# A change to a kernel

A Trainium2 kernel in raw Bass. Each change is traced through the code before it is run; then its result is given, and at the end why.

## The inputs

From the reference program:

~~~python
D_MODEL = 1024
BATCH = 1
SEQ = 1024
DEPTH = 2
N_MIXERS = 2
N_POOL_LAYERS = (DEPTH + 1) // 2
N_MLSTM_LAYERS = DEPTH // 2
POOL_WINDOWS = (2, 4, 8, 16)
N_POOL_GROUPS = len(POOL_WINDOWS)
POOL_GROUP_DIM = D_MODEL // N_POOL_GROUPS
N_HEADS = 4
DV = D_MODEL // N_HEADS
DQK = DV // 2
CHUNK = 64
QK_W = N_HEADS * DQK
V_W = N_HEADS * DV
MLSTM_IN_W = 2 * QK_W + 2 * V_W + 2 * N_HEADS
D_FF = int(math.ceil(8 * D_MODEL / 3 / 256) * 256)
EPS = 1e-6
kernel_name = "hybrid_pool_mlstm_swiglu_trunk"
_drawn_inputs = setup_inputs
def setup_inputs(seed: int = 0) -> dict:
    key = jax.random.key(seed)
    ks = jax.random.split(key, 16)
    f32 = jnp.float32
    nrm = lambda k, shape, s: jax.random.normal(k, shape, f32) * s
    fgate_bias = jnp.linspace(3.0, 6.0, N_HEADS, dtype=f32)
    gate_bias = jnp.concatenate([
        nrm(ks[6], (N_MLSTM_LAYERS, N_HEADS), 0.1),
        fgate_bias[None, :] + nrm(ks[7], (N_MLSTM_LAYERS, N_HEADS), 0.1)], axis=-1)
    return {
        "x": nrm(ks[0], (BATCH, SEQ, D_MODEL), 1.0),
        "pool_norm": 1.0 + nrm(ks[1], (N_POOL_LAYERS, D_MODEL), 0.02),
        "pool_w": nrm(ks[2], (N_POOL_LAYERS, N_POOL_GROUPS, POOL_GROUP_DIM, POOL_GROUP_DIM), POOL_GROUP_DIM ** -0.5),
        "pool_scale": 0.5 + nrm(ks[3], (N_POOL_LAYERS, D_MODEL), 0.05),
        "mlstm_norm": 1.0 + nrm(ks[4], (N_MLSTM_LAYERS, D_MODEL), 0.02),
        "mlstm_w_in": nrm(ks[5], (N_MLSTM_LAYERS, D_MODEL, MLSTM_IN_W), D_MODEL ** -0.5),
        "mlstm_gate_bias": gate_bias,
        "mlstm_head_norm": 1.0 + nrm(ks[8], (N_MLSTM_LAYERS, V_W), 0.02),
        "mlstm_w_out": nrm(ks[9], (N_MLSTM_LAYERS, V_W, D_MODEL), V_W ** -0.5),
        "ffn_norm": 1.0 + nrm(ks[10], (DEPTH, D_MODEL), 0.02),
        "ffn_w_in": nrm(ks[11], (DEPTH, D_MODEL, 2 * D_FF), D_MODEL ** -0.5),
        "ffn_w_out": nrm(ks[12], (DEPTH, D_FF, D_MODEL), D_FF ** -0.5),
        "final_norm": 1.0 + nrm(ks[13], (D_MODEL,), 0.02),
    }
def setup_inputs(seed=0):
    import zlib
    import numpy as np
    out = dict(_drawn_inputs(seed))
    spreads = {}
    factors = {'pool_norm': 4.416, 'mlstm_norm': 3.206, 'mlstm_head_norm': 6.903, 'final_norm': 2.741}
    for name, (base, spread) in spreads.items():
        noise = np.random.default_rng([zlib.crc32(name.encode()), seed]).standard_normal(out[name].shape)
        drawn = base * np.exp(spread * noise) if base else spread * noise
        out[name] = __import__('jax').numpy.asarray(drawn.astype(out[name].dtype))
    for name, factor in factors.items():
        out[name] = (out[name] * factor).astype(out[name].dtype)
    return out
~~~

## The kernel

This version passes the check below. Parts that the changes do not touch are left out, as marked.

~~~python
import concourse.bass as bass
from concourse import mybir
from concourse.alu_op_type import AluOpType as ALU
F32 = mybir.dt.float32
F32R = mybir.dt.float32r
ACT = mybir.ActivationFunctionType
P = 128
D = 1024
NT = 1024
HALF = 512
KD = D // P
D_FF = 2816
NJ = D_FF // P
FFN_BLOCKS = [(0, 8), (8, 7), (15, 7)]
HEADS = 4
DQK = 128
DV = 256
QSCALE = DQK ** -0.5
CH = 128
NCH = NT // CH
EPS = 1e-6
TINY = 2.0e-38
NEG = -3.0e38
GROUPS = 4
LONGEST = 16
T_POOL = 0
T_FFN0 = 2
N_FFN = 2 * NJ + 3 * KD
T_GATE = T_FFN0 + N_FFN
T_QKV = T_GATE + 1
T_O = T_QKV + 16
T_OUT = T_O + 8
T_FFN1 = T_OUT + 8
T_END = T_FFN1 + N_FFN
G_POOL, G_SCALE, G_MLSTM, G_HEAD, G_FFN0, G_FFN1, G_FINAL = range(7)
def unit(n, half):
    return 2 * n + 12 + half
SEED = 4
GATE_STEPS = 12
N_CONSTS = 5 + 6 * GROUPS
def lagged(h, c, lag):
    return (h, c - lag, h * NCH + (c - lag)) if c >= lag else (h - 1, c - lag + NCH, h * NCH + (c - lag))
def chunk_ok(h, c, lag):
    return not isinstance(h, int) or 0 <= h * NCH + c - lag < HEADS * NCH
class Semaphores:
    pass
def made(i):
    return i + (SEED + 1)
def freed(i):
    return i + (SEED - 1)
def build(nc, x, pool_norm, pool_w, pool_scale, mlstm_norm, mlstm_w_in, mlstm_gate_bias, mlstm_head_norm,
          mlstm_w_out, ffn_norm, ffn_w_in, ffn_w_out, final_norm, out):
    h_spill = nc.dram_tensor("h_spill", [P, KD, NT], F32, kind="Internal").ap()
    rows_dram = nc.dram_tensor("rows_dram", [HEADS, 2, NT], F32, kind="Internal").ap()
    base = (nc.sbuf_base + 31) // 32 * 32
    arena_bytes = 212768
    nc.alloc_sbuf_tensor("arena", [P, arena_bytes // 4], F32)
    cursor = [base]
    def at(name, shape, dt, offset=None):
        size = 4
        for s in shape[1:]:
            size *= s
        if offset is None:
            offset = cursor[0]
            cursor[0] += (size + 31) // 32 * 32
            assert cursor[0] <= base + arena_bytes, (name, cursor[0] - base)
        return nc.alloc_sbuf_tensor_at(name, shape, dt, offset=offset)
# ... lines 68 to 82 left out
    minus_half = at("minus_half", [P, 1], F32)
    cols = at("cols", [P, 3, NCH, HEADS], F32)
    m_prev = at("m_prev", [P, NCH], F32)
    rstd_tok = at("rstd_tok", [P, KD], F32)
    o_tmp = cursor[0]
    R = at("R", [P, NT], F32)
# ... lines 89 to 120 left out
    def core(name, shape):
        t = at(name, shape, F32, cursor_core[0])
        size = 4
        for s in shape[1:]:
            size *= s
        cursor_core[0] += (size + 31) // 32 * 32
        assert cursor_core[0] <= base + arena_bytes
        return t
    bc = core("bc", [P, 4, 2, CH])
    stage = core("stage", [P, 2, 4, CH])
    kwv = core("kwv", [P, 2, CH + DV + 1])
    dmat = core("dmat", [P, 2, CH])
    smat = core("smat", [P, 2, CH])
    qs = core("qs", [P, 2, CH])
    state = core("state", [P, DV + 1])
    hn = core("hn", [P, 2, DV])
# ... lines 137 to 139 left out
    bank = [nc.alloc_psum_tensor(f"bank{i}", [P, HALF], F32) for i in range(8)]
    s = Semaphores()
    x_loaded = [nc.alloc_semaphore(f"x_loaded{t}") for t in range(KD)]
    s.gains_loaded = nc.alloc_semaphore("gains_loaded")
    s.bias_loaded = nc.alloc_semaphore("bias_loaded")
    s.gate_i_loaded = nc.alloc_semaphore("gate_i_loaded")
    s.raw_even = nc.alloc_semaphore("raw_even")
    s.raw_odd = nc.alloc_semaphore("raw_odd")
    s.w_hi = nc.alloc_semaphore("w_hi")
    s.w_ready = nc.alloc_semaphore("w_ready")
    s.unit_done = nc.alloc_semaphore("unit_done")
    s.unit_read = nc.alloc_semaphore("unit_read")
    s.consts = nc.alloc_semaphore("consts")
    s.gains_t = nc.alloc_semaphore("gains_t")
    s.gains_ready = nc.alloc_semaphore("gains_ready")
    s.xt_done = nc.alloc_semaphore("xt_done")
    s.xt_read = nc.alloc_semaphore("xt_read")
    s.x_ssq = nc.alloc_semaphore("x_ssq")
    s.x_var = nc.alloc_semaphore("x_var")
    s.x_rstd = nc.alloc_semaphore("x_rstd")
    s.xs_ready = nc.alloc_semaphore("xs_ready")
    s.pool_done = nc.alloc_semaphore("pool_done")
    s.sq_done = nc.alloc_semaphore("sq_done")
    s.acc_done = nc.alloc_semaphore("acc_done")
    s.acc_zeroed = nc.alloc_semaphore("acc_zeroed")
    s.stat_done = nc.alloc_semaphore("stat_done")
    s.var_ready = nc.alloc_semaphore("var_ready")
    s.sd_ready = nc.alloc_semaphore("sd_ready")
    s.rstd_ready = nc.alloc_semaphore("rstd_ready")
    s.pool_hi = nc.alloc_semaphore("pool_hi")
    s.pool_ready = nc.alloc_semaphore("pool_ready")
    s.x_hi = nc.alloc_semaphore("x_hi")
    s.x_ready = nc.alloc_semaphore("x_ready")
    s.silu_done = nc.alloc_semaphore("silu_done")
    s.silu_scaled = nc.alloc_semaphore("silu_scaled")
    s.act_hi = nc.alloc_semaphore("act_hi")
    s.a_ready = nc.alloc_semaphore("a_ready")
    s.spilled = nc.alloc_semaphore("spilled")
    s.h_back = nc.alloc_semaphore("h_back")
    s.rows_out = nc.alloc_semaphore("rows_out")
    s.gate_chain = nc.alloc_semaphore("gate_chain")
    s.gate_act = nc.alloc_semaphore("gate_act")
    s.rows_final = nc.alloc_semaphore("rows_final")
    s.cols_done = nc.alloc_semaphore("cols_done")
    s.cols_ready = nc.alloc_semaphore("cols_ready")
    s.o_sig = nc.alloc_semaphore("o_sig")
    s.o_ready = nc.alloc_semaphore("o_ready")
    s.staged = nc.alloc_semaphore("staged")
    s.tr_done = nc.alloc_semaphore("tr_done")
    s.kw_ready = nc.alloc_semaphore("kw_ready")
    s.v_ready = nc.alloc_semaphore("v_ready")
    s.factor_chain = nc.alloc_semaphore("factor_chain")
    s.den_ready = nc.alloc_semaphore("den_ready")
    s.bc0 = nc.alloc_semaphore("bc0")
    s.bc1 = nc.alloc_semaphore("bc1")
    s.bc2 = nc.alloc_semaphore("bc2")
    s.bc3 = nc.alloc_semaphore("bc3")
    s.z_ready = nc.alloc_semaphore("z_ready")
    s.d_ready = nc.alloc_semaphore("d_ready")
    s.st_done = nc.alloc_semaphore("st_done")
    s.s_ready = nc.alloc_semaphore("s_ready")
    s.qs_ready = nc.alloc_semaphore("qs_ready")
    s.num_done = nc.alloc_semaphore("num_done")
    s.cupd_done = nc.alloc_semaphore("cupd_done")
    s.c_updated = nc.alloc_semaphore("c_updated")
    s.ssq_ready = nc.alloc_semaphore("ssq_ready")
    s.rs_ready = nc.alloc_semaphore("rs_ready")
    s.hn_ready = nc.alloc_semaphore("hn_ready")
    s.ht_done = nc.alloc_semaphore("ht_done")
    s.y_ready = nc.alloc_semaphore("y_ready")
    s.y_hi = nc.alloc_semaphore("y_hi")
    s.y_lo = nc.alloc_semaphore("y_lo")
    s.core_consts = nc.alloc_semaphore("core_consts")
    s.waits_passed = nc.alloc_semaphore("waits_passed")
    s.fin_scaled = nc.alloc_semaphore("fin_scaled")
    s.var_tok = nc.alloc_semaphore("var_tok")
    s.sd_tok = nc.alloc_semaphore("sd_tok")
    s.rstd_tok_ready = nc.alloc_semaphore("rstd_tok_ready")
    s.ft_done = nc.alloc_semaphore("ft_done")
    s.ft_read_v = nc.alloc_semaphore("ft_read_v")
    s.ft_read_a = nc.alloc_semaphore("ft_read_a")
    s.out_even = nc.alloc_semaphore("out_even")
    s.out_odd = nc.alloc_semaphore("out_odd")
# ... lines 223 to 226 left out
    def blk3(ap):
        return ap.rearrange("p (a n) -> p a n", a=1)
    def one(t, c, cols_):
        return t[:, bass.ds(c, 1), cols_]
    w_in_view = [ffn_w_in[l].rearrange("(k p) m -> p k m", p=P) for l in range(2)]
    w_out_view = [ffn_w_out[l].rearrange("(k p) m -> p k m", p=P) for l in range(2)]
# ... lines 233 to 243 left out
    def _(sp):
# ... lines 245 to 258 left out
        def load(n, par, src, nb=KD):
            sp.wait_ge(s.w_ready, n - 1)
            sp.dma_start(wraw[:, par, 0:nb, :], src).then_inc(raw_loaded[par], 16)
        def ffn_loads(stage):
            l, n0, j0, nb, _, _ = stage
            with sp.Fori(0, nb) as j:
                for part in range(2):
                    load(n0 + part + 2 * j, (n0 + part) % 2,
                         w_in_view[l][:, :, bass.ds(j * P + (part * D_FF + j0 * P), P)])
            with sp.Fori(0, KD // 2) as c:
                for part in range(2):
                    load(n0 + 2 * nb + part + 2 * c, (n0 + part) % 2,
                         w_out_view[l][:, j0:j0 + nb, bass.ds(c * (2 * P) + part * P, P)], nb)
        for st in ffn_stages[:3]:
            ffn_loads(st)
# ... lines 274 to 280 left out
        def mix_loads(n0, c0, count):
            with sp.Fori(0, count // 2) as c:
                for part in range(2):
                    load(n0 + part + 2 * c, (n0 + part) % 2,
                         w_mix[:, :, bass.ds(c * (2 * P) + (c0 + part) * P, P)])
        mix_loads(T_QKV, 0, 16)
        sp.wait_ge(s.rows_final, 3)
# ... lines 288 to 293 left out
        with sp.Fori(0, HEADS) as h:
            for c in range(NCH):
                sp.wait_ge(s.c_updated, h * NCH + (c + 1))
                sp.dma_start(bc[:, c % 4, :, :],
                             rows_dram[bass.ds(h, 1), :, c * CH:(c + 1) * CH].to_broadcast([P, 2, CH])) \
                  .then_inc(bc_loaded[c % 4], 16)
        sp.wait_ge(s.staged, 2 * SEED + 2 * HEADS * NCH)
# ... lines 301 to 303 left out
        with sp.Fori(1, KD // 2) as c:
            for part in range(2):
                load(T_OUT + part + 2 * c, (T_OUT + part) % 2,
                     w_mix_out[:, :, bass.ds(c * (2 * P) + part * P, P)])
        for st in ffn_stages[3:]:
            ffn_loads(st)
# ... lines 310 to 316 left out
    def _(pool):
        g = nc.gpsimd
        for sem in (s.tr_done, s.z_ready, s.d_ready, s.st_done, s.s_ready, s.qs_ready, s.num_done, s.kw_ready,
                    s.v_ready, s.cupd_done, s.c_updated, s.hn_ready, s.ht_done, s.y_ready, s.y_hi, s.y_lo, s.ssq_ready,
                    s.den_ready, s.rs_ready):
            pool.sem_inc(sem, SEED)
        pool.sem_inc(s.staged, 2 * SEED)
        g.memset(ident[:, :], 0.0).then_inc(s.consts, 1)
        g.memset(ones[:, :], 1.0).then_inc(s.consts, 1)
        g.memset(causal[:, :], 0.0).then_inc(s.consts, 1)
        pool.wait_ge(s.consts, 3)
        g.affine_select(out=ident[:, :], in_=ident[:, :], compare_op=ALU.not_equal, fill=1.0, base=0,
                        pattern=[[-1, P]], channel_multiplier=1).then_inc(s.consts, 1)
# ... lines 330 to 334 left out
        for gr in range(GROUPS):
# ... lines 336 to 338 left out
            g.memset(win_prev[:, gr, :], 1.0 / win).then_inc(s.consts, 1)
        pool.wait_ge(s.consts, 5 + GROUPS)
        for gr in range(GROUPS):
            win = 2 << gr
            g.tensor_copy(win_first[:, gr, 0:win], inv_count[:, 0:win]).then_inc(s.consts, 1)
        pool.wait_ge(s.consts, 5 + 2 * GROUPS)
        for gr in range(GROUPS):
            win = 2 << gr
# ... lines 347 to 349 left out
            g.affine_select(out=win_prev[:, gr, :], in_=win_prev[:, gr, :], compare_op=ALU.is_ge, fill=0.0,
                            base=win - 1 - P, pattern=[[-1, LONGEST]], channel_multiplier=1).then_inc(s.consts, 1)
        pool.wait_ge(s.consts, 5 + 3 * GROUPS)
        for gr in range(GROUPS):
            win = 2 << gr
            for m in (win_main, win_first):
                last = g.affine_select(out=m[:, gr, :], in_=m[:, gr, :], compare_op=ALU.is_ge, fill=0.0,
                                       base=win - 1, pattern=[[-1, P]], channel_multiplier=1)
            last.then_inc(s.consts, 1)
        pool.wait_ge(s.consts, 5 + 4 * GROUPS)
        for gr in range(GROUPS):
            for m in (win_main, win_first):
                g.tensor_tensor(m[:, gr, :], m[:, gr, :], ident[:, :], ALU.subtract).then_inc(s.consts, 1)
        for t in range(KD):
            pool.wait_ge(s.x_var, t + 1)
            g.tensor_tensor(tok_stat[:, 1, t:t + 1], tok_stat[:, 0, t:t + 1], minus_half[:, :], ALU.pow) \
             .then_inc(s.x_rstd, 1)
        pool.wait_ge(s.o_ready, 16)
        for p in range(2):
            g.memset(kwv[:, p, CH + DV:CH + DV + 1], 1.0).then_inc(s.core_consts, 1)
        pool.wait_ge(s.core_consts, 2)
        def chunk_step(h, c):
            if chunk_ok(h, c, 0):
                i, tok = h * NCH + c, slice(c * CH, (c + 1) * CH)
                pool.wait_ge(s.st_done, freed(i))
                pool.wait_ge(s.qs_ready, freed(i))
                g.tensor_copy(stage[:, c % 2, 0:1, :], qkv[:, bass.ds(h, 1), tok])
                g.tensor_copy(stage[:, c % 2, 1:2, :], qkv[:, bass.ds(h + HEADS, 1), tok]).then_inc(s.staged, 1)
                g.tensor_copy(stage[:, c % 2, 2:4, :], qkv[:, bass.ds(h * 2 + 2 * HEADS, 2), tok]) \
                 .then_inc(s.staged, 1)
            if chunk_ok(h, c, 1):
                hh, cc, i = lagged(h, c, 1)
                ty = tiny[:, cc % 2, :]
                pool.wait_ge(s.den_ready, made(i))
                pool.wait_ge(s.ssq_ready, made(i))
                pool.wait_ge(s.hn_ready, freed(i))
                def link(step, ins):
                    ins.then_inc(s.factor_chain, 1)
                    pool.wait_ge(s.factor_chain, i * 5 + step)
                link(1, g.tensor_copy(ty[:, 7:8], cols[:, 2, cc, bass.ds(hh, 1)]))
                pool.sem_inc(s.waits_passed, 1)
                link(2, g.tensor_scalar(ty[:, 2:3], ty[:, 0:1], ty[:, 7:8], None, ALU.max))
                link(3, g.tensor_tensor(ty[:, 3:4], ty[:, 2:3], ty[:, 2:3], ALU.mult))
                pool.sem_inc(s.waits_passed, 1)
                link(4, g.tensor_scalar(ty[:, 4:5], ty[:, 3:4], EPS, TINY, ALU.mult, ALU.add))
                link(5, g.tensor_tensor(ty[:, 5:6], ty[:, 1:2], ty[:, 4:5], ALU.add))
                g.tensor_tensor(ty[:, 6:7], ty[:, 5:6], minus_half[:, :], ALU.pow).then_inc(s.rs_ready, 1)
        for c in range(NCH):
            chunk_step(0, c)
        with pool.Fori(1, HEADS) as h:
            for c in range(NCH):
                chunk_step(h, c)
        chunk_step(HEADS, 0)
    @blk.tensor
    def _(pe):
        mmul = nc.tensor.matmul
        pe.wait_ge(s.consts, 5)
        for t in range(KD):
            pe.wait_ge(x_loaded[t], 16)
            for part in range(2):
                k = 2 * t + part
                if k >= 4:
                    pe.wait_ge(s.xt_read, k - 3)
                for b in range(4):
                    last = nc.tensor.transpose(bank[k % 4][:, b * P:(b + 1) * P],
                                               x_tok[:, t, (4 * part + b) * P:(4 * part + b + 1) * P], ident[:, :])
                last.then_inc(s.xt_done, 1)
        pe.wait_ge(s.gains_loaded, 16 * 7)
        nc.tensor.transpose(bank[7][:, 0:56], gain_rows[0:56, :], ident[0:56, 0:56]).then_inc(s.gains_t, 1)
        def stats(index):
            for half in range(2):
                pe.wait_ge(s.acc_done, 2 * KD * (index + 1) - 1 + half)
                mmul(bank[4 + half][:, :], ones[:, :], acc[:, halves[half]], start=True, stop=True) \
                    .then_inc(s.stat_done, 1)
        def pool_block(c):
            g = c // 2
# ... lines 426 to 482 left out
        def pairs(n0, start, end, *args, **kw):
            with pe.Fori(start, end) as i:
                for part in range(2):
                    tile_products(2 * i + (n0 + part), (n0 + part) % 2, *args, **kw)
        def x_blocks(index):
            return lambda k, half: pe.wait_ge(s.x_ready, 2 * (KD * index + k) + half + 1)
        def ffn(stage, x_index):
            l, n0, j0, nb, first, _ = stage
            if first:
                tile_products(n0, n0 % 2, x_hi_of[l], x_lo_of[l], ready=x_blocks(x_index),
                              after_half=lambda half: stats(x_index) if half == 0 else None)
                tile_products(n0 + 1, (n0 + 1) % 2, x_hi_of[l], x_lo_of[l])
            pairs(n0, int(first), nb, x_hi_of[l], x_lo_of[l])
            j_all = l * NJ + j0
            pairs(n0 + 2 * nb, 0, KD // 2, a_hi[l], a_lo[l], nb,
                  ready=lambda k, half: pe.wait_ge(s.a_ready, 2 * (j_all + k) + half + 1))
# ... lines 499 to 510 left out
        pairs(T_O, 0, 4, xhi, xlo)
        def chunk_step(h, c):
            if chunk_ok(h, c, 0):
                i, p = h * NCH + c, c % 2
                pe.wait_ge(s.staged, i * 2 + (2 * SEED + 2))
                pe.wait_ge(s.s_ready, freed(i))
                pe.wait_ge(s.v_ready, freed(i))
                mmul(bank[6 + p][:, 0:CH], stage[:, p, 1, :], stage[:, p, 0, :], start=True, stop=True)
                for b in range(2):
                    last = nc.tensor.transpose(bank[6 + p][:, (b + 1) * CH:(b + 2) * CH], stage[:, p, 2 + b, :],
                                               ident[:, :])
                last.then_inc(s.st_done, 1)
                pe.wait_ge(s.kw_ready, freed(i))
                nc.tensor.transpose(bank[4 + p][:, 0:CH], stage[:, p, 1, :], ident[:, :]).then_inc(s.tr_done, 1)
            if chunk_ok(h, c, 1):
                _, cc, i = lagged(h, c, 1)
                p = cc % 2
                pe.wait_ge(s.s_ready, made(i))
                pe.wait_ge(s.v_ready, made(i))
                pe.wait_ge(s.hn_ready, freed(i))
                num = mmul(bank[p][:, 0:DV + 1], smat[:, p, :], kwv[:, p, CH:], start=True, stop=cc == 0)
                pe.wait_ge(s.kw_ready, made(i))
                pe.wait_ge(s.c_updated, i + SEED)
                pe.wait_ge(s.qs_ready, made(i))
                if cc:
                    num = mmul(bank[p][:, 0:DV + 1], qs[:, p, :], state[:, :], start=False, stop=True)
                num.then_inc(s.num_done, 1)
                mmul(bank[2][:, 0:DV + 1], kwv[:, p, 0:CH], kwv[:, p, CH:], start=True, stop=True) \
                    .then_inc(s.cupd_done, 1)
            if chunk_ok(h, c, 3):
                _, cc, i = lagged(h, c, 3)
                pe.wait_ge(s.hn_ready, made(i))
                pe.wait_ge(s.y_ready, i + SEED)
                for b in range(2):
                    last = nc.tensor.transpose(bank[3][:, b * CH:(b + 1) * CH],
                                               hn[:, cc % 2, b * CH:(b + 1) * CH], ident[:, :])
                last.then_inc(s.ht_done, 1)
        pe.wait_ge(s.unit_read, unit(T_O + 7, 1) + 1)
        pe.wait_ge(s.cols_ready, 1)
        for c in range(NCH):
            chunk_step(0, c)
        with pe.Fori(1, HEADS) as h:
            for c in range(NCH):
                chunk_step(h, c)
        for c in range(3):
            chunk_step(HEADS, c)
        pe.wait_ge(s.y_ready, SEED + HEADS * NCH)
        pe.wait_ge(s.c_updated, SEED + HEADS * NCH)
# ... lines 559 to 578 left out
    def _(act):
        fn = nc.scalar.activation
        def plain_wait():
            act.sem_inc(s.waits_passed, 1)
        def split_hi(n, par):
            act.wait_ge(raw_loaded[par], n * 8 + (16 - 8 * par))
            act.wait_ge(s.unit_done, n * 2 + (unit(0, 1) - 3))
            fn(whi[par][:, :, :], wraw[:, par, :, :], ACT.Copy).then_inc(s.w_hi, 1)
        def square(h, c, half, k):
            if not isinstance(k, int) or k >= 2:
                act.wait_ge(s.acc_done, k - 1)
            plain_wait()
            fn(blk3(sq[:, half, :]), one(h, c, halves[half]), ACT.Square).then_inc(s.sq_done, 1)
        def root(index):
            for half in range(2):
                act.wait_ge(s.var_ready, 2 * index + half + 1)
                fn(R[:, halves[half]], R[:, halves[half]], ACT.Sqrt).then_inc(s.sd_ready, 1)
        def high_of_x(h, c, half, gain_row, last=False, layer=0):
            plain_wait()
            fn(one(x_fin if last else x_hi_of[layer], c, halves[half]), one(h, c, halves[half]), ACT.Copy,
               scale=gain[:, gain_row, bass.ds(c, 1)]).then_inc(s.fin_scaled if last else s.x_hi, 1)
        for t in range(2):
            act.wait_ge(raw_loaded[t], 16)
            fn(whi[t][:, :, :], wraw[:, t, :, :], ACT.Copy).then_inc(s.w_hi, 1)
        for t in range(KD):
            act.wait_ge(x_loaded[t], 16)
            if t:
                act.wait_ge(s.x_ssq, t)
            fn(square_bin[:, :], x_tok[:, t, :], ACT.Square, accum_out=tok_stat[:, 0, t:t + 1]).then_inc(s.x_ssq, 1)
        act.wait_ge(s.gains_ready, 1)
        for g in range(GROUPS + 1):
            if g < GROUPS:
                if g >= 2:
                    act.wait_ge(s.unit_done, 4 * (g - 1))
                for c in (2 * g, 2 * g + 1):
                    for half in range(2):
                        k = 2 * c + half
                        act.wait_ge(s.pool_done, k + 1)
                        fn(pool_hi_buf[:, c % 4, halves[half]], bank[4 + k % 4][:, :], ACT.Copy,
                           scale=gain[:, G_POOL, c:c + 1]).then_inc(s.pool_hi, 1)
            if g == GROUPS - 1:
                act.wait_ge(s.unit_done, 8)
                act.wait_ge(raw_loaded[0], 32)
                fn(whi[0][:, :, :], wraw[:, 0, :, :], ACT.Copy).then_inc(s.w_hi, 1)
            if g:
                for c in (2 * g - 2, 2 * g - 1):
                    for half in range(2):
                        act.wait_ge(s.unit_read, 2 * c + half + 1)
                        high_of_x(h0, c, half, G_FFN0)
                        square(h0, c, half, 2 * c + half)
        def ffn_in_pair(stage, j, stat_index=None):
            l, n0 = stage[:2]
            n, par = j * 2 + n0, n0 % 2
            jj = (j + (l * NJ + stage[2])) * 2
            split_hi(n + 1, 1 - par)
            if stat_index is not None:
                root(stat_index)
            for half in range(2):
                act.wait_ge(s.unit_read, n * 2 + (unit(0, half) + 1))
                fn(gate_buf[:, half, :], gate_buf[:, half, :], ACT.Silu).then_inc(s.silu_done, 1)
            split_hi(n + 2, par)
            for half in range(2):
                act.wait_ge(s.unit_read, (n + 1) * 2 + (unit(0, half) + 1))
                plain_wait()
                fn(one(a_hi[l], j, halves[half]), blk3(act_buf[:, half, :]), ACT.Copy).then_inc(s.act_hi, 1)
        def out_pair(n0, i, h, completes, gain_row, sq0, final=False, last=False, spill=False):
            for part in range(2):
# ... lines 646 to 648 left out
                if completes:
# ... lines 650 to 653 left out
                    if spill:
                        act.dma_start(h_spill[:, bass.ds(i * 2 + part, 1), :], h[:, bass.ds(i * 2 + part, 1), :]) \
                           .then_inc(s.spilled, 16)
        def ffn(stage, stat_index, gain_row, sq0, final):
            l, n0, j0, nb, first, closes = stage
            if first:
                ffn_in_pair(stage, 0, stat_index)
            with act.Fori(int(first), nb) as j:
                ffn_in_pair(stage, j)
            final = final and closes
            with act.Fori(0, 3 if final else 4) as i:
                out_pair(n0 + 2 * nb, i, h_of[l], closes, gain_row, sq0, final, spill=closes and l == 0)
            if final:
                out_pair(n0 + 2 * nb, 3, h_of[l], closes, gain_row, sq0, final, last=True)
# ... lines 668 to 673 left out
        rows = slice(0, HEADS)
        fn(uu[rows, :], lf[rows, :], ACT.Abs, bias=bias_f[rows, :]).then_inc(s.gate_act, 1)
        fn(gi[rows, :], gi[rows, :], ACT.Identity, bias=bias_i[rows, :]).then_inc(s.gate_act, 1)
        act.wait_ge(s.gate_act, 1)
        fn(uu[rows, :], uu[rows, :], ACT.Exp, scale=-1.0).then_inc(s.gate_act, 1)
        act.wait_ge(s.gate_act, 3)
        fn(uu[rows, :], uu[rows, :], ACT.Ln, bias=1.0).then_inc(s.gate_act, 1)
        for n in range(T_QKV + 1, T_QKV + 5):
            split_hi(n, n % 2)
        act.wait_ge(s.gate_chain, GATE_STEPS)
        fn(ri[rows, 1, :], ri[rows, 1, :], ACT.Exp).then_inc(s.rows_final, 1)
        fn(ww[rows, :], ww[rows, :], ACT.Exp).then_inc(s.rows_final, 1)
        fn(gi[rows, :], mm[rows, :], ACT.Exp, scale=-1.0).then_inc(s.rows_final, 1)
        with act.Fori(2, 8) as i:
            for part in range(2):
                n0 = T_QKV + part
                split_hi(i * 2 + (n0 + 1), (n0 + 1) % 2)
        with act.Fori(0, 4) as i:
            for part in range(2):
                n0 = T_O + part
                split_hi(i * 2 + (n0 + 1), (n0 + 1) % 2)
                for half in range(2):
                    act.wait_ge(s.unit_read, i * 4 + (unit(n0, half) + 1))
                    fn(gate_buf[:, half, :], gate_buf[:, half, :], ACT.Sigmoid).then_inc(s.o_sig, 1)
        def chunk_step(h, c):
            if chunk_ok(h, c, 0):
                i, p = h * NCH + c, c % 2
                act.wait_ge(s.z_ready, made(i))
                fn(dmat[:, p, :], dmat[:, p, :], ACT.Exp).then_inc(s.d_ready, 1)
                act.wait_ge(s.tr_done, made(i))
                act.wait_ge(s.cupd_done, freed(i))
                plain_wait()
                fn(kwv[:, p, 0:CH], bank[4 + p][:, 0:CH], ACT.Copy, scale=cols[:, 1, c, bass.ds(h, 1)]) \
                    .then_inc(s.kw_ready, 1)
            if chunk_ok(h, c, 1):
                _, cc, i = lagged(h, c, 1)
                p = cc % 2
                act.wait_ge(s.num_done, made(i))
                act.wait_ge(s.rs_ready, freed(i))
                fn(tiny[:, p, 0:1], bank[p][:, DV:DV + 1], ACT.Abs).then_inc(s.den_ready, 1)
                act.wait_ge(s.ssq_ready, i + SEED)
                fn(core_bin[:, :], bank[p][:, 0:DV], ACT.Square, scale=DV ** -0.5, accum_out=tiny[:, p, 1:2]) \
                    .then_inc(s.ssq_ready, 1)
            if chunk_ok(h, c, 2):
                _, cc, i = lagged(h, c, 2)
                p = cc % 2
                act.wait_ge(s.rs_ready, made(i))
                act.wait_ge(s.ht_done, freed(i))
                fn(hn[:, p, :], bank[p][:, 0:DV], ACT.Copy, scale=tiny[:, p, 6:7]).then_inc(s.hn_ready, 1)
            if chunk_ok(h, c, 3):
                hh, cc, i = lagged(h, c, 3)
                act.wait_ge(s.y_ready, made(i))
                plain_wait()
                fn(xhi[:, bass.ds(hh * 2, 2), cc * CH:(cc + 1) * CH], yt[:, cc % 2, :, :], ACT.Copy) \
                    .then_inc(s.y_hi, 1)
        act.wait_ge(s.cols_ready, 1)
        act.wait_ge(s.core_consts, 2)
        act.wait_ge(s.unit_done, unit(T_O + 7, 1) + 1)
        for c in range(NCH):
            chunk_step(0, c)
        with act.Fori(1, HEADS) as h:
            for c in range(NCH):
                chunk_step(h, c)
        for c in range(3):
            chunk_step(HEADS, c)
        act.wait_ge(s.acc_zeroed, 4)
        with act.Fori(0, 4) as i:
            out_pair(T_OUT, i, h1, True, G_FFN1, 2 * KD * 2)
        for st in ffn_stages[3:]:
            ffn(st, 2, G_FINAL, 2 * KD * 3, True)
        act.wait_ge(s.var_tok, 1)
        fn(rstd_tok[:, :], rstd_tok[:, :], ACT.Sqrt).then_inc(s.sd_tok, 1)
        act.wait_ge(s.rstd_tok_ready, 1)
        for t in range(KD):
            act.wait_ge(s.ft_done, 2 * t + 2)
            if t >= 2:
                act.wait_ge(out_stored[t % 2], 16 * (t // 2))
            fn(out_rows[:, t % 2, HALF:], bank[(2 * t + 1) % 4][:, :], ACT.Copy, scale=rstd_tok[:, t:t + 1]) \
                .then_inc(s.ft_read_a, 1)
    @blk.vector
    def _(dve):
        v = nc.vector
        def split_lo(n, par):
            dve.wait_ge(s.w_hi, n + 1)
            v.tensor_tensor(wlo[par][:, :, :], wraw[:, par, :, :], whi[par][:, :, :].bitcast(F32), ALU.subtract) \
             .then_inc(s.w_ready, 1)
        def add_square(half, k):
            dve.wait_ge(s.sq_done, k + 1)
            if not isinstance(k, int) or k >= 2:
                dve.wait_ge(s.acc_done, k - 1)
            v.tensor_tensor(acc[:, halves[half]], acc[:, halves[half]], sq[:, half, :], ALU.add) \
             .then_inc(s.acc_done, 1)
        def rstd(index):
            for half in range(2):
                dve.wait_ge(s.stat_done, 2 * index + half + 1)
                v.tensor_scalar(R[:, halves[half]], bank[4 + half][:, :], 1.0 / D, EPS, ALU.mult, ALU.add) \
                 .then_inc(s.var_ready, 1)
            for half in range(2):
                dve.wait_ge(s.sd_ready, 2 * index + half + 1)
                v.reciprocal(R[:, halves[half]], R[:, halves[half]]).then_inc(s.rstd_ready, 1)
            v.memset(acc[:, :], 0.0).then_inc(s.acc_zeroed, 1)
            dve.wait_ge(s.rstd_ready, 2 * index + 2)
            dve.wait_ge(s.acc_zeroed, index + 2 + (index > 1))
# ... lines 777 to 796 left out
        def low_of_x(h, c, half, gain_row, k, layer=0):
            dve.wait_ge(s.x_hi, k + 1)
            v.scalar_tensor_tensor(one(x_lo_of[layer], c, halves[half]), one(h, c, halves[half]),
                                   gain[:, gain_row, bass.ds(c, 1)],
                                   one(x_hi_of[layer], c, halves[half]).bitcast(F32), ALU.mult, ALU.subtract) \
             .then_inc(s.x_ready, 1)
# ... lines 803 to 825 left out
        def unit_bank(n0, half):
            return bank[2 * (n0 % 2) + half]
        def ffn_in_pair(stage, j, stat_index=None):
            l, n0 = stage[:2]
            n, par = j * 2 + n0, n0 % 2
            jj = (j + (l * NJ + stage[2])) * 2
            split_lo(n + 1, 1 - par)
            if stat_index is not None:
# ... lines 834 to 851 left out
        def out_pair(n0, i, h, completes, gain_row, x0, sq0, final=False, last=False):
            for part in range(2):
# ... lines 854 to 857 left out
                for half in range(2):
# ... lines 859 to 861 left out
                    if completes:
# ... lines 863 to 865 left out
                        add_square(half, i * 4 + (sq0 + 2 * part + half))
        def ffn(stage, stat_index, gain_row, x0, sq0, final):
            l, n0, j0, nb, first, closes = stage
            if first:
                ffn_in_pair(stage, 0, stat_index)
            with dve.Fori(int(first), nb) as j:
                ffn_in_pair(stage, j)
            final = final and closes
            with dve.Fori(0, 3 if final else 4) as i:
                out_pair(n0 + 2 * nb, i, h_of[l], closes, gain_row, x0, sq0, final)
            if final:
                out_pair(n0 + 2 * nb, 3, h_of[l], closes, gain_row, x0, sq0, final, last=True)
# ... lines 878 to 891 left out
        def glink(ins):
            gsteps[0] += 1
            ins.then_inc(s.gate_chain, 1)
            dve.wait_ge(s.gate_chain, gsteps[0])
        def by_chunk(ap):
            return ap.rearrange("p (c t) -> p c t", t=CH)
        def gates_log():
            dve.wait_ge(s.gate_act, 1)
            dve.wait_ge(s.bias_loaded, 32)
            glink(v.tensor_scalar(lf[rows, :], lf[rows, :], bias_f[rows, :], 0.0, ALU.add, ALU.min))
            dve.wait_ge(s.gate_act, 4)
            glink(v.tensor_tensor(lf[rows, :], lf[rows, :], uu[rows, :], ALU.subtract))
            glink(v.memset(ww[rows, :], 1.0))
            glink(v.memset(by_chunk(ww[rows, :])[:, :, 0:1], 0.0))
        def gates_scan():
            glink(v.tensor_tensor_scan(bb[rows, :], ww[rows, :], lf[rows, :], 0.0, ALU.mult, ALU.add))
            glink(v.tensor_tensor_scan(mm[rows, :], lf[rows, :], gi[rows, :], 0.0, ALU.add, ALU.max))
        def gates_rows():
            glink(v.tensor_tensor(ri[rows, 0, :], bb[rows, :], mm[rows, :], ALU.subtract))
            glink(v.tensor_tensor(uu[rows, :], gi[rows, :], bb[rows, :], ALU.subtract))
            glink(v.memset(m_prev[rows, 0:1], 0.0))
            glink(v.tensor_copy(m_prev[rows, 1:NCH], by_chunk(mm[rows, :])[:, 0:NCH - 1, CH - 1]))
        def gates_logs():
            glink(v.tensor_tensor(by_chunk(ri[rows, 1, :]), by_chunk(ri[rows, 0, :]),
                                  m_prev[rows, :].rearrange("p (c a) -> p c a", a=1)
                                  .to_broadcast([HEADS, NCH, CH]), ALU.add))
            glink(v.tensor_tensor(by_chunk(ww[rows, :]), by_chunk(uu[rows, :]),
                                  by_chunk(ri[rows, 0, :])[:, :, CH - 1:CH].to_broadcast([HEADS, NCH, CH]),
                                  ALU.add))
        def qkv_tile(i, part, gate_part=None):
            n0 = T_QKV + part
            split_lo(i * 2 + (n0 + 1), (n0 + 1) % 2)
            if gate_part is not None:
                gate_part()
            for half in range(2):
                dve.wait_ge(s.unit_done, i * 4 + (unit(n0, half) + 1))
                v.tensor_tensor(one(qkv, i * 2 + part, halves[half]), blk3(unit_bank(n0, half)[:, :]),
                                blk3(R[:, halves[half]]), ALU.mult).then_inc(s.unit_read, 1)
# ... lines 930 to 933 left out
        assert gsteps[0] == GATE_STEPS
        with dve.Fori(2, 8) as i:
            for part in range(2):
                qkv_tile(i, part)
        dve.wait_ge(s.cols_done, 1)
        v.tensor_copy(cols[:, :, :, :].rearrange("p a b c -> p (a b c)"), bank[4][:, 0:3 * NCH * HEADS]) \
         .then_inc(s.cols_ready, 1)
        dve.wait_ge(s.rows_out, 16)
        with dve.Fori(0, 4) as i:
            for part in range(2):
                n0 = T_O + part
                split_lo(i * 2 + (n0 + 1), (n0 + 1) % 2)
                for half in range(2):
                    dve.wait_ge(s.unit_done, i * 4 + (unit(n0, half) + 1))
                    v.tensor_tensor(gate_buf[:, half, :], unit_bank(n0, half)[:, :], R[:, halves[half]], ALU.mult) \
                     .then_inc(s.unit_read, 1)
                    dve.wait_ge(s.o_sig, i * 4 + (2 * part + half + 1))
                    v.tensor_scalar(one(sig_o, i * 2 + part, halves[half]), blk3(gate_buf[:, half, :]),
                                    gain[:, G_HEAD, bass.ds(i * 2 + part, 1)], None, ALU.mult) \
                     .then_inc(s.o_ready, 1)
        def chunk_step(h, c):
            if chunk_ok(h, c, 0):
                i, p = h * NCH + c, c % 2
                dve.wait_ge(bc_loaded[c % 4], h * 32 + 16 * (c // 4 + 1))
                v.scalar_tensor_tensor(dmat[:, p, :], bc[:, c % 4, 0, :], cols[:, 0, c, bass.ds(h, 1)],
                                       causal[:, :], ALU.add, ALU.add).then_inc(s.z_ready, 1)
                dve.wait_ge(s.staged, i * 2 + (2 * SEED + 2))
                dve.wait_ge(s.num_done, freed(i))
                v.scalar_tensor_tensor(qs[:, p, :], stage[:, p, 0, :], QSCALE, bc[:, c % 4, 1, :],
                                       ALU.mult, ALU.mult).then_inc(s.qs_ready, 1)
                dve.wait_ge(s.st_done, made(i))
                dve.wait_ge(s.cupd_done, freed(i))
                v.tensor_copy(kwv[:, p, CH:CH + DV], bank[6 + p][:, CH:CH + DV]).then_inc(s.v_ready, 1)
            if chunk_ok(h, c, 1):
                _, cc, i = lagged(h, c, 1)
                dve.wait_ge(s.cupd_done, made(i))
                dve.wait_ge(s.c_updated, i + SEED)
                if cc:
                    v.scalar_tensor_tensor(state[:, :], state[:, :], bc[:, cc % 4, 1, CH - 1:CH],
                                           bank[2][:, 0:DV + 1], ALU.mult, ALU.add).then_inc(s.c_updated, 1)
                else:
                    v.tensor_copy(state[:, :], bank[2][:, 0:DV + 1]).then_inc(s.c_updated, 1)
            if chunk_ok(h, c, 0):
                i, p = h * NCH + c, c % 2
                dve.wait_ge(s.d_ready, made(i))
                v.scalar_tensor_tensor(smat[:, p, :], bank[6 + p][:, 0:CH], QSCALE, dmat[:, p, :],
                                       ALU.mult, ALU.mult).then_inc(s.s_ready, 1)
            if chunk_ok(h, c, 3):
                hh, cc, i = lagged(h, c, 3)
                dve.wait_ge(s.ht_done, made(i))
                dve.wait_ge(s.y_lo, freed(i))
                v.tensor_tensor(yt[:, cc % 2, :, :], bank[3][:, 0:DV].rearrange("p (a t) -> p a t", a=2),
                                sig_o[:, bass.ds(hh * 2, 2), cc * CH:(cc + 1) * CH], ALU.mult) \
                 .then_inc(s.y_ready, 1)
            if chunk_ok(h, c, 4):
                hh, cc, i = lagged(h, c, 4)
                tok = slice(cc * CH, (cc + 1) * CH)
                dve.wait_ge(s.y_hi, made(i))
                v.tensor_tensor(xlo[:, bass.ds(hh * 2, 2), tok], yt[:, cc % 2, :, :],
                                xhi[:, bass.ds(hh * 2, 2), tok].bitcast(F32), ALU.subtract).then_inc(s.y_lo, 1)
        dve.wait_ge(s.cols_ready, 1)
        dve.wait_ge(s.o_ready, 16)
        for c in range(NCH):
            chunk_step(0, c)
        with dve.Fori(1, HEADS) as h:
            for c in range(NCH):
                chunk_step(h, c)
        for c in range(4):
            chunk_step(HEADS, c)
        dve.wait_ge(s.y_hi, SEED + HEADS * NCH)
        dve.wait_ge(s.y_lo, SEED + HEADS * NCH)
        v.memset(acc[:, :], 0.0).then_inc(s.acc_zeroed, 1)
        dve.wait_ge(s.acc_zeroed, 4)
        dve.wait_ge(s.h_back, 16)
        with dve.Fori(0, 4) as i:
            out_pair(T_OUT, i, h1, True, G_FFN1, 2 * KD * 2, 2 * KD * 2)
        for st in ffn_stages[3:]:
            ffn(st, 2, G_FINAL, None, 2 * KD * 3, True)
        dve.wait_ge(s.stat_done, 7)
        v.tensor_scalar(rstd_tok[:, :], bank[4][:, 0:KD], 1.0 / D, EPS, ALU.mult, ALU.add).then_inc(s.var_tok, 1)
        dve.wait_ge(s.sd_tok, 1)
        v.reciprocal(rstd_tok[:, :], rstd_tok[:, :]).then_inc(s.rstd_tok_ready, 1)
        dve.wait_ge(s.rstd_tok_ready, 1)
        for t in range(KD):
            dve.wait_ge(s.ft_done, 2 * t + 1)
            if t >= 2:
                dve.wait_ge(out_stored[t % 2], 16 * (t // 2))
            v.tensor_scalar(out_rows[:, t % 2, 0:HALF], bank[(2 * t) % 4][:, :], rstd_tok[:, t:t + 1], None,
                            ALU.mult).then_inc(s.ft_read_v, 1)
    block.__exit__(None, None, None)
_INS = ["x", "pool_norm", "pool_w", "pool_scale", "mlstm_norm", "mlstm_w_in", "mlstm_gate_bias",
        "mlstm_head_norm", "mlstm_w_out", "ffn_norm", "ffn_w_in", "ffn_w_out", "final_norm"]
_OUTS = [((1, NT, D), "float32")]
def kernel(**inputs):
# ... lines 1028 to 1033 left out
    for name in _INS:
        a = _np.ascontiguousarray(inputs[name])
        arrays[f"in_{name}_dram"] = a
        args.append(nc.dram_tensor(f"in_{name}_dram", a.shape, _mybir.dt.from_np(a.dtype), kind="ExternalInput").ap())
    for i, (shape, dtype) in enumerate(_OUTS):
        dt = _mybir.dt.from_np(_np.dtype(dtype))
        args.append(nc.dram_tensor(f"out_{i}_dram", shape, dt, kind="ExternalOutput").ap())
# ... lines 1041 to 1045 left out
~~~

## The check

Each version is built for the chip and then run in the instruction-level simulator with its race detector on. The run must end, and the outputs must be finite and agree with the reference within bounds. A version can fail by a data race, a semaphore race, a deadlock, NaN or inf, wrong values, a read of memory that it has not written, or a refusal by the build. The simulator fills memory that was never written with NaN and refuses most reads of bytes that still belong to an earlier tile.

## Change 1, to the kernel above

~~~diff
--- before.py
+++ after.py
@@ -377,8 +377,8 @@
                 g.tensor_copy(stage[:, c % 2, 1:2, :], qkv[:, bass.ds(h + HEADS, 1), tok]).then_inc(s.staged, 1)
                 g.tensor_copy(stage[:, c % 2, 2:4, :], qkv[:, bass.ds(h * 2 + 2 * HEADS, 2), tok]) \
                  .then_inc(s.staged, 1)
-            if chunk_ok(h, c, 1):
-                hh, cc, i = lagged(h, c, 1)
+            if chunk_ok(h, c, 2):
+                hh, cc, i = lagged(h, c, 2)
                 ty = tiny[:, cc % 2, :]
                 pool.wait_ge(s.den_ready, made(i))
                 pool.wait_ge(s.ssq_ready, made(i))
@@ -399,7 +399,8 @@
         with pool.Fori(1, HEADS) as h:
             for c in range(NCH):
                 chunk_step(h, c)
-        chunk_step(HEADS, 0)
+        for c in range(2):
+            chunk_step(HEADS, c)
     @blk.tensor
     def _(pe):
         mmul = nc.tensor.matmul
@@ -700,13 +701,16 @@
                 i, p = h * NCH + c, c % 2
                 act.wait_ge(s.z_ready, made(i))
                 fn(dmat[:, p, :], dmat[:, p, :], ACT.Exp).then_inc(s.d_ready, 1)
+            if chunk_ok(h, c, 1):
+                hh, cc, i = lagged(h, c, 1)
+                p = cc % 2
                 act.wait_ge(s.tr_done, made(i))
                 act.wait_ge(s.cupd_done, freed(i))
                 plain_wait()
-                fn(kwv[:, p, 0:CH], bank[4 + p][:, 0:CH], ACT.Copy, scale=cols[:, 1, c, bass.ds(h, 1)]) \
+                fn(kwv[:, p, 0:CH], bank[4 + p][:, 0:CH], ACT.Copy, scale=cols[:, 1, cc, bass.ds(hh, 1)]) \
                     .then_inc(s.kw_ready, 1)
-            if chunk_ok(h, c, 1):
-                _, cc, i = lagged(h, c, 1)
+            if chunk_ok(h, c, 2):
+                _, cc, i = lagged(h, c, 2)
                 p = cc % 2
                 act.wait_ge(s.num_done, made(i))
                 act.wait_ge(s.rs_ready, freed(i))
@@ -714,14 +718,14 @@
                 act.wait_ge(s.ssq_ready, i + SEED)
                 fn(core_bin[:, :], bank[p][:, 0:DV], ACT.Square, scale=DV ** -0.5, accum_out=tiny[:, p, 1:2]) \
                     .then_inc(s.ssq_ready, 1)
-            if chunk_ok(h, c, 2):
-                _, cc, i = lagged(h, c, 2)
+            if chunk_ok(h, c, 3):
+                _, cc, i = lagged(h, c, 3)
                 p = cc % 2
                 act.wait_ge(s.rs_ready, made(i))
                 act.wait_ge(s.ht_done, freed(i))
                 fn(hn[:, p, :], bank[p][:, 0:DV], ACT.Copy, scale=tiny[:, p, 6:7]).then_inc(s.hn_ready, 1)
-            if chunk_ok(h, c, 3):
-                hh, cc, i = lagged(h, c, 3)
+            if chunk_ok(h, c, 4):
+                hh, cc, i = lagged(h, c, 4)
                 act.wait_ge(s.y_ready, made(i))
                 plain_wait()
                 fn(xhi[:, bass.ds(hh * 2, 2), cc * CH:(cc + 1) * CH], yt[:, cc % 2, :, :], ACT.Copy) \
@@ -734,7 +738,7 @@
         with act.Fori(1, HEADS) as h:
             for c in range(NCH):
                 chunk_step(h, c)
-        for c in range(3):
+        for c in range(4):
             chunk_step(HEADS, c)
         act.wait_ge(s.acc_zeroed, 4)
         with act.Fori(0, 4) as i:
@@ -954,18 +958,22 @@
         def chunk_step(h, c):
             if chunk_ok(h, c, 0):
                 i, p = h * NCH + c, c % 2
+                dve.wait_ge(s.s_ready, freed(i))
                 dve.wait_ge(bc_loaded[c % 4], h * 32 + 16 * (c // 4 + 1))
                 v.scalar_tensor_tensor(dmat[:, p, :], bc[:, c % 4, 0, :], cols[:, 0, c, bass.ds(h, 1)],
                                        causal[:, :], ALU.add, ALU.add).then_inc(s.z_ready, 1)
+            if chunk_ok(h, c, 1):
+                _, cc, i = lagged(h, c, 1)
+                p = cc % 2
                 dve.wait_ge(s.staged, i * 2 + (2 * SEED + 2))
                 dve.wait_ge(s.num_done, freed(i))
-                v.scalar_tensor_tensor(qs[:, p, :], stage[:, p, 0, :], QSCALE, bc[:, c % 4, 1, :],
+                v.scalar_tensor_tensor(qs[:, p, :], stage[:, p, 0, :], QSCALE, bc[:, cc % 4, 1, :],
                                        ALU.mult, ALU.mult).then_inc(s.qs_ready, 1)
                 dve.wait_ge(s.st_done, made(i))
                 dve.wait_ge(s.cupd_done, freed(i))
                 v.tensor_copy(kwv[:, p, CH:CH + DV], bank[6 + p][:, CH:CH + DV]).then_inc(s.v_ready, 1)
-            if chunk_ok(h, c, 1):
-                _, cc, i = lagged(h, c, 1)
+            if chunk_ok(h, c, 2):
+                _, cc, i = lagged(h, c, 2)
                 dve.wait_ge(s.cupd_done, made(i))
                 dve.wait_ge(s.c_updated, i + SEED)
                 if cc:
@@ -973,20 +981,21 @@
                                            bank[2][:, 0:DV + 1], ALU.mult, ALU.add).then_inc(s.c_updated, 1)
                 else:
                     v.tensor_copy(state[:, :], bank[2][:, 0:DV + 1]).then_inc(s.c_updated, 1)
-            if chunk_ok(h, c, 0):
-                i, p = h * NCH + c, c % 2
+            if chunk_ok(h, c, 1):
+                _, cc, i = lagged(h, c, 1)
+                p = cc % 2
                 dve.wait_ge(s.d_ready, made(i))
                 v.scalar_tensor_tensor(smat[:, p, :], bank[6 + p][:, 0:CH], QSCALE, dmat[:, p, :],
                                        ALU.mult, ALU.mult).then_inc(s.s_ready, 1)
-            if chunk_ok(h, c, 3):
-                hh, cc, i = lagged(h, c, 3)
+            if chunk_ok(h, c, 4):
+                hh, cc, i = lagged(h, c, 4)
                 dve.wait_ge(s.ht_done, made(i))
                 dve.wait_ge(s.y_lo, freed(i))
                 v.tensor_tensor(yt[:, cc % 2, :, :], bank[3][:, 0:DV].rearrange("p (a t) -> p a t", a=2),
                                 sig_o[:, bass.ds(hh * 2, 2), cc * CH:(cc + 1) * CH], ALU.mult) \
                  .then_inc(s.y_ready, 1)
-            if chunk_ok(h, c, 4):
-                hh, cc, i = lagged(h, c, 4)
+            if chunk_ok(h, c, 5):
+                hh, cc, i = lagged(h, c, 5)
                 tok = slice(cc * CH, (cc + 1) * CH)
                 dve.wait_ge(s.y_hi, made(i))
                 v.tensor_tensor(xlo[:, bass.ds(hh * 2, 2), tok], yt[:, cc % 2, :, :],
@@ -998,7 +1007,7 @@
         with dve.Fori(1, HEADS) as h:
             for c in range(NCH):
                 chunk_step(h, c)
-        for c in range(4):
+        for c in range(5):
             chunk_step(HEADS, c)
         dve.wait_ge(s.y_hi, SEED + HEADS * NCH)
         dve.wait_ge(s.y_lo, SEED + HEADS * NCH)
~~~

### Trace

1. The hunks, in diff order.
   - Pool tail (`ty`, `factor_chain`, `rs_ready`): lag 1 to lag 2. Its epilogue goes from one step to `range(2)`.
   - ACT `kwv[:, p, 0:CH]` copy from `bank[4 + p]`: lag 0 to 1, now indexed by `cc`, `hh`.
   - ACT Abs/Square (`tiny`, `den_ready`, `ssq_ready`): 1 to 2. `hn`: 2 to 3. `xhi`: 3 to 4. ACT epilogue: 3 to 4 steps.
   - DVE: new wait `s.s_ready, freed(i)` before `dmat`. `qs` and the V copy: 0 to 1. `state`: 1 to 2. `smat`: 0 to 1. `yt`: 3 to 4. `xlo`: 4 to 5. DVE epilogue: 4 to 5 steps.
   - PE, SP and the Pool staging lines keep their places.

2. Semaphore arithmetic. `SEED` is 4 and chunk j brings a count to j+5. `made(i)` = i+5 therefore means chunk i is done, and `freed(i)` = i+3 means chunk i-2 is done. With i=0, `freed` is 3 and the seed already meets it. `i + SEED` means chunk i-1 is done.

3. Epilogues. The last chunk is 31. Pool lag 2 reaches it at step 33, so `range(2)` fits. PE lag 3 reaches it at step 34 with its unchanged `range(3)`. ACT lag 4 needs step 35 and DVE lag 5 needs step 36, and `range(4)` and `range(5)` supply them. At the front, `chunk_ok(0, c, lag)` drops negative chunks. In `lagged`, h=1, c=0, lag 5 gives head 0, cc=3, i=3, which is right. Counts agree.

4. Deadlock? Take step n.
   - DVE runs dmat(n), which needs s_ready(n-2) from its own step n-1. It also needs bc(n), whose load needs c_updated(n-4) from DVE step n-2.
   - qs(n-1) needs staged(n-1) and num_done(n-3). The V copy needs st_done(n-1). state(n-2) needs cupd_done(n-2), made in PE step n-1. smat(n-1) needs ACT Exp(n-1).
   - PE step n needs s_ready(n-2) first, then kw_ready(n-2) from ACT step n-1. num(n-1) then needs smat(n-1), qs(n-1) and c_updated(n-2) from DVE step n, kw_ready(n-1) from ACT step n, and hn_ready(n-3) from ACT step n.
   - ACT hn(n-3) needs rs_ready(n-3) from Pool step n-1. Pool tail(n-2) needs den_ready(n-2) from ACT step n, which needs num_done(n-2) from PE step n-1.
   - PE ht(n-3) needs y_ready(n-4) from DVE step n, which needs ht_done(n-4) from PE step n-1.

   Each edge goes to an earlier step or to an acyclic place in the same step. First trips: at n=1, PE waits for smat(0), DVE step 1 makes it after st_done(0), and ACT step 1 makes kw(0) after z_ready(1). At the end, step 32 omits dmat(32) but still runs smat(31) and K(31). No cycle appears.

5. `dmat` reuse. dmat(n) overwrites the slot that smat(n-2) read. The added `dve.wait_ge(s.s_ready, freed(i))` covers it, and smat(n-2) itself followed d_ready(n-2). Closed.

6. `bc` reuse. The load of chunk n+4 into slot n%4 waits for `c_updated` at `h * NCH + (c + 1)`, which is state(n). That update reads the slot last, one step after qs(n). For c=0 of head 1 the target is 9, chunk 4, hence slot 0, as required. Closed.

7. `smat`, `qs`, `kwv` and banks.
   - qs(n-1) waits for num_done(n-3), and smat(n-1) comes later in the same DVE step. kwv halves wait for cupd_done(n-3).
   - bank[6+p] is rewritten after s_ready(n-2) and v_ready(n-2), bank[4+p] after kw_ready(n-2), bank[p] after hn_ready(n-3) for num(n-1), and bank[2] after c_updated(n-2).
   - state(n-2) waits for cupd_done(n-2), which follows num(n-2) on PE. The Trainium skill's tensor page states that matmuls complete in program order.

8. `tiny`, `hn`, `yt`. Abs(n-2) waits rs_ready(n-4). The factor in column 6 is rewritten after hn_ready(n-4). hn(n-3) waits ht_done(n-5). yt(n-4) waits y_lo(n-6), which itself followed y_hi(n-6). Closed.

9. `stage` reuse: who still reads slot n%2 when Pool writes chunk n? Pool waits `s.st_done, freed(i)` and `s.qs_ready, freed(i)`, both for chunk n-2. Readers of stage(n-2) are the score matmul and V transposes (covered by st_done), DVE qs (covered by qs_ready), and a later PE read:
   `nc.tensor.transpose(bank[4 + p][:, 0:CH], stage[:, p, 1, :], ident[:, :]).then_inc(s.tr_done, 1)`.
   This K transpose comes after the `st_done` increment and a `kw_ready` wait. Pool never waits on `tr_done`.

10. What ordered it before? At Pool step n-1 the old lag-1 tail waited `den_ready, made(n-2)`. ACT made that only after num_done(n-2), which PE issued after kw_ready(n-2), and ACT made kw_ready(n-2) after tr_done(n-2). So before stage(n) Pool already knew tr_done(n-2).

11. After the change, Pool step n-1 runs tail(n-3) and knows only den_ready(n-3), hence tr_done(n-3). Does another wait help? qs_ready(n-2) is issued in DVE step n-1, behind s_ready(n-3), bc, staged(n-2) and num_done(n-4). None reaches tr(n-2). st_done(n-2) sits before that transpose on PE. `hn_ready, freed` is older still.

12. By hand at n=2: Pool step 1 has no tail. Pool step 2 waits st_done>=5 and qs_ready>=5, which are chunk 0. It then copies q into stage[:,0,0] and K of chunk 2 into stage[:,0,1]. PE's K transpose of chunk 0 reads stage[:,0,1] with tr_done going to 5, unobserved by Pool. At n=10, Pool knows tr(7) while the reader is tr(8). At n=31, it knows tr(28) against tr(29). The transpose will often be finished in time, since it follows the V transposes closely, but no wait says so. A delayed PE would read the wrong K.

13. Weighing. Allocation, operands and counts are unchanged or legal, and no deadlock was found. The missing edge is the Pool write of `stage[:, c % 2, 1:2, :]` against the PE K transpose of two chunks earlier, and it exists from chunk 2 onward. Values would probably come out right by timing, so the race detector is what should report first. Some omitted lines touch units and loads, but the chunk core is fully printed. The forecast is a data race on `stage`.

Verdict before the run: it fails with a data race (chance of passing: 12 in 100).

### Result

The version failed with a data race.

~~~text
RaceCondition: Single-core race (core 0)
WRITE(stage_99) without proper synchronization with prior op READ(stage_99) which is PE instruction #4681, but this WRITE is only synchronized with PE instructions through #4680.
Prior Instruction I-3125 :  PE Matmult wait:S[kw_ready]>=3 out=[dt.float32@bank4_set:[[512, 128], [1, 128]]] in=[dt.float32@ident_56_set:[[128, 128], [1, 128]], dt.float32@stage_99_set+128:[[1024, 128], [1, 128]]] start_tensor_calc=True stop_tensor_calc=True is_transpose=True tile_size=(128, 128) tile_position=(0, 0)  update:S[tr_done]++1
Current Instruction I-773 :  PL TensorCopy out=[dt.float32@stage_99_set+128:[[1024, 128], [1, 128]]] in=[dt.float32@qkv_77_set+4352:[[16384, 128], [1, 128]]]  update:S[staged]++1
~~~

## Trying a fix

Steps 9 to 12 found this fault. PE #4681 is the K transpose I-3125, reading `stage_99_set+128` and raising `tr_done`; Pool's I-773 rewrites that slot, synchronized only through #4680. Pool must wait for `tr_done` of chunk i-2, which leaves the new lags intact.

~~~diff
--- before.py
+++ after.py
@@ -374,4 +374,5 @@
                 pool.wait_ge(s.st_done, freed(i))
                 pool.wait_ge(s.qs_ready, freed(i))
+                pool.wait_ge(s.tr_done, freed(i))
                 g.tensor_copy(stage[:, c % 2, 0:1, :], qkv[:, bass.ds(h, 1), tok])
                 g.tensor_copy(stage[:, c % 2, 1:2, :], qkv[:, bass.ds(h + HEADS, 1), tok]).then_inc(s.staged, 1)
~~~

The wait asks for count i+3, which the seed meets for chunks 0 and 1 and the K transpose of chunk i-2 meets afterwards. That transpose sits in PE step n-2 and needs only older `kw_ready` work, so no cycle forms. No space or count changes. The remaining risk is a second ordering that the old Pool tail supplied, perhaps to an omitted line; the printed core shows none, so a pass is likely. Chance of passing: 90 in 100.

The patched version passed the check.

The pass confirms that the added wait closes the reported pair and builds no deadlock; the patched version was not run on a chip. It cures the fault, gives up no lag of the change, and makes the neighbouring `st_done` wait redundant. "Pool must wait" holds at chunk 2 only. "needs only older `kw_ready` work" is false: in PE order that transpose also follows the `staged`, `s_ready` and `v_ready` waits.

## Why change 1 failed

An increment covers nothing issued after it, as the code's order on PE shows. Before the change, the lag-1 tail in Pool step 1 waited `den_ready` for chunk 0, hence `num_done`, a matmul issued after the K transposes of chunks 0 and 1. From chunk 3 on, tail(n-3) still gives that cover. The Trainium skill's page "Trainium Architecture — The Big Picture" calls unsynchronised concurrent access to the same memory a real hazard, so a chip is exposed at chunk 2; timing may hide it.

The trace in hindsight. The forecast of the trace was right. Step 9 decided it, finding the K transpose after `st_done` with Pool never waiting on `tr_done`; step 12's n=2 is the reported pair.

Step 11, "hence tr_done(n-3)", understates the cover: PE step n-2 issues transpose(n-2) before num(n-3), so den_ready(n-3) covers tr(n-2). So step 12's "knows tr(7)" and "tr(28)" should be tr(8) and tr(29), and step 13's "exists from chunk 2 onward" should be chunk 2 alone.

Step 10, "issued after kw_ready(n-2)", fails for cc=0: `num` is then the matmul issued before that wait. PE order gave the protection.

Step 6, "reads the slot last", fails for cc=0, where the `state` copy reads only `bank[2]`; qs does.

The patched version's pass supports the no-deadlock finding of step 4.

To carry over. When a software pipeline stage is moved a step later, list the buffers that its waits protected for other stages on the same engine, and check the first trips separately, where the delayed stage has not yet run. For each reuse, compare the last reader with the latest instruction of its engine that the writer's waits, direct or through other engines, show to be complete.
